# A change to a kernel

A Trainium2 kernel in raw Bass. Each change is traced through the code before it is run; then its result is given, and at the end why.

## The inputs

From the reference program:

~~~python
D_MODEL = 1024
BATCH = 1
SEQ = 1024
DEPTH = 1
PLE_DIM = 256
N_HEADS = 16
N_KV_HEADS = 2
HEAD_DIM = 64
GROUP = N_HEADS // N_KV_HEADS
ATTN_WIDTH = N_HEADS * HEAD_DIM
KV_WIDTH = N_KV_HEADS * HEAD_DIM
CONV_WIDTH = D_MODEL
CONV_KERNEL = 31
WINDOW = 128
BLOCK = 128
ROPE_DIM = HEAD_DIM // 4
ROPE_THETA = 500000.0
N_BRANCH = 2
EPS = 1e-6
MAX_POS_OFFSET = 1024
COL_SIZES = (CONV_WIDTH, CONV_WIDTH, CONV_WIDTH,
             ATTN_WIDTH, KV_WIDTH, KV_WIDTH, ATTN_WIDTH,
             D_MODEL, D_MODEL)
IN_WIDTH = sum(COL_SIZES)
kernel_name = "hybrid_conformer_conv_swa_sink_gated_merge"
_drawn_inputs = setup_inputs
def setup_inputs(seed: int = 0) -> dict:
    key = jax.random.key(seed)
    ks = jax.random.split(key, 20)
    f32 = jnp.float32
    x = jax.random.normal(ks[0], (BATCH, SEQ, D_MODEL), f32)
    p = jax.random.normal(ks[1], (DEPTH, BATCH, SEQ, PLE_DIM), f32)
    offsets = jax.random.randint(ks[2], (BATCH, 1), 0, MAX_POS_OFFSET, dtype=jnp.int32)
    positions = offsets + jnp.arange(SEQ, dtype=jnp.int32)[None, :]
    w_in = jax.random.normal(ks[3], (DEPTH, D_MODEL, IN_WIDTH), f32) * D_MODEL ** -0.5
    ln_pre = 1.0 + 0.05 * jax.random.normal(ks[4], (DEPTH, D_MODEL), f32)
    ln_post = 1.0 + 0.05 * jax.random.normal(ks[5], (DEPTH, D_MODEL), f32)
    w_dw = jax.random.normal(ks[6], (DEPTH, CONV_KERNEL, CONV_WIDTH), f32) * CONV_KERNEL ** -0.5
    b_dw = 0.02 * jax.random.normal(ks[7], (DEPTH, CONV_WIDTH), f32)
    conv_ln_g = 1.0 + 0.05 * jax.random.normal(ks[8], (DEPTH, CONV_WIDTH), f32)
    conv_ln_b = 0.02 * jax.random.normal(ks[9], (DEPTH, CONV_WIDTH), f32)
    w_pw = jax.random.normal(ks[10], (DEPTH, CONV_WIDTH, CONV_WIDTH), f32) * CONV_WIDTH ** -0.5
    sinks = 0.5 * jax.random.normal(ks[11], (DEPTH, N_HEADS), f32)
    w_br_conv = jax.random.normal(ks[12], (DEPTH, CONV_WIDTH, D_MODEL), f32) * CONV_WIDTH ** -0.5
    w_br_attn = jax.random.normal(ks[13], (DEPTH, ATTN_WIDTH, D_MODEL), f32) * ATTN_WIDTH ** -0.5
    w_out = jax.random.normal(ks[14], (DEPTH, D_MODEL, D_MODEL), f32) * D_MODEL ** -0.5
    w_ple_gate = jax.random.normal(ks[15], (DEPTH, D_MODEL, D_MODEL), f32) * D_MODEL ** -0.5
    w_ple_proj = jax.random.normal(ks[16], (DEPTH, PLE_DIM, D_MODEL), f32) * PLE_DIM ** -0.5
    return {"x": x, "p": p, "positions": positions, "w_in": w_in, "ln_pre": ln_pre,
            "ln_post": ln_post, "w_dw": w_dw, "b_dw": b_dw, "conv_ln_g": conv_ln_g,
            "conv_ln_b": conv_ln_b, "w_pw": w_pw, "sinks": sinks, "w_br_conv": w_br_conv,
            "w_br_attn": w_br_attn, "w_out": w_out, "w_ple_gate": w_ple_gate,
            "w_ple_proj": w_ple_proj}
def setup_inputs(seed=0):
    import zlib
    import numpy as np
    out = dict(_drawn_inputs(seed))
    spreads = {}
    factors = {'conv_ln_b': 4.323, 'sinks': 8.0}
    for name, (base, spread) in spreads.items():
        noise = np.random.default_rng([zlib.crc32(name.encode()), seed]).standard_normal(out[name].shape)
        drawn = base * np.exp(spread * noise) if base else spread * noise
        out[name] = __import__('jax').numpy.asarray(drawn.astype(out[name].dtype))
    for name, factor in factors.items():
        out[name] = (out[name] * factor).astype(out[name].dtype)
    return out
~~~

## The kernel

This version passes the check below. Parts that the changes do not touch are left out, as marked.

~~~python
from contextlib import ExitStack
import concourse.bass as bass
from concourse import mybir
F32 = mybir.dt.float32
F32R = mybir.dt.float32r
I32 = mybir.dt.int32
U32 = mybir.dt.uint32
ALU = mybir.AluOpType
ACT = mybir.ActivationFunctionType
AX_X = mybir.AxisListType.X
P = 128
D = 1024
S = 1024
KT = D // P
HALF = 512
PLE_KT = 2
TAPS = 31
PAD = TAPS - 1
HEADS = 16
NB = S // P
HD = 64
SUB = 32
EPS = 1e-6
SCALE = HD ** -0.5
ROT = 16
END_PARTS = (slice(512, 768), slice(768, 1024))
END_BANKS = (slice(0, 256), slice(768, 1024))
LAST_PARTS = (slice(0, 128), slice(128, 256), slice(256, 512), slice(512, 768), slice(768, 1024))
NEG = -3.0e38
MAGIC = 12582912.0
ROOT_SEED = 1597463007.0
ANGLES = S // 16
TWO_PI = (6.28125, 0.0019350051879882812, 3.0199159819567e-07)
Q0 = 4
PLAIN_Q = (3, 7)
C0 = 6
D0 = 14
E0 = 22
H0 = 30
I0 = 46
TILES = 62
WTILES = 46
PAIRS = KT // 2
KP = KT // 2
P1, P2, P6, Q5, P7, Q3, P4 = range(7)
GLU, VAL, GCONV, CGATE, QUERY, KV = range(6)
EARLY = [(GLU, 1), (VAL, 1), (GCONV, 0), (GCONV, 1), (GLU, 2), (VAL, 2), (GCONV, 2), (GCONV, 3), (GLU, 3), (VAL, 3)]
EARLY += [(QUERY, i) for i in range(3)] + [(CGATE, i) for i in range(PAIRS)] + [(KV, 0)]
ORDER = (P1, Q5, P6, P2, P7, Q3, P4)
PLACE = {n: idx for idx, n in enumerate(ORDER)}
EARLY_PRODUCTS = 7 * len(EARLY)
EARLY_LAST = EARLY_PRODUCTS - 7
VALUES = {s: c for c, s in enumerate(s for s, (kind, _) in enumerate(EARLY) if kind == VAL)}
READS = {s: 2 if kind in (QUERY, KV) else 4 for s, (kind, _) in enumerate(EARLY) if kind != VAL}
SAME = [s for s, (kind, _) in enumerate(EARLY) if kind in (QUERY, KV)]
# ... lines 56 to 61 stand in the diff
OTHER_TAPS = {P1: 4, Q5: 4, P6: 3, P2: 4, P7: 3, Q3: 2, P4: 4}
VAL_TAPS = {P1: 4, Q5: 3, P6: 3, P2: 3, P7: 1, Q3: 1, P4: 3}
F, G = range(2)
SEQ = [(F, i, n) for i in range(PAIRS) for n in range(7)]
SEQ += [(G, 0, P1), (G, 0, P2), (G, 1, P1), (G, 1, P2)]
SEQ += [(G, i, n) for i in range(2) for n in range(P6, P4 + 1)]
SEQ += [(G, i, n) for i in range(2, PAIRS) for n in range(7)]
AT = {product: b for b, product in enumerate(SEQ)}
PRODUCTS = len(SEQ)
LAST_PAIR = PRODUCTS - 7
KEEPS = {product: c for c, product in enumerate(x for x in SEQ if x[2] in (P1, P6, Q5, P7))}
HIGHS = {part: c for c, part in enumerate((
    ("a11", 0), ("a11", 1), ("a11", 2), ("a22", 0), ("a12", 0), ("s2", 0), ("a11", 3), ("s1", 0), ("s3", 0), ("s4", 0),
    ("a12", 3), ("s2", 3), ("s1", 3), ("s3", 3), ("a22", 3), ("s4", 3)))}
LOWS = {part: c for c, part in enumerate((
    ("a11", 0), ("a11", 1), ("a11", 2), ("a22", 0), ("a12", 0), ("s2", 0), ("a11", 3), ("s1", 0), ("a12", 3), ("s2", 3),
    ("s1", 3), ("s3", 0), ("s3", 3), ("s4", 0), ("a22", 3), ("s4", 3)))}
SUMS = {part: c for c, part in enumerate((
    ("s1", 0), ("s3", 0), ("s2", 0), ("s1", 1), ("s3", 1), ("s2", 1), ("s1", 2), ("s3", 2), ("s2", 2), ("s4", 0),
    ("s1", 3), ("s3", 3), ("s2", 3), ("s4", 3)))}
PLE_STEPS = 2
FIRST = 4 * P
WARM_UP = 12
PLE_FREES = (1, 1, 1, 3, 1, 1, 2, 1)
COL = {name: 8 * j for j, name in enumerate(("ln_pre", "ln_post", "ln_g", "ln_b", "b_dw"))}
COL_TAPS = 40
COL_INV = COL_TAPS + KT * TAPS
NCOL = COL_INV + 1
def build(nc, dram):
    with ExitStack() as ctx:
        def sem(name):
            return ctx.enter_context(nc.semaphore(name))
        KB = 1024
        start = (nc.sbuf_base + 31) // 32 * 32
        RA, RB, RC, RD, RE = (start + 32 * KB * j for j in range(5))
        W = start + 160 * KB
        GB = W + 24 * KB
        def at(name, shape, dt, offset):
            return nc.alloc_sbuf_tensor_at(name, [P] + shape, dt, offset=offset)
        h_hi = at("h_hi", [KT, S], F32R, RA)
        h_lo = at("h_lo", [KT, S], F32R, RB)
        ple_out = at("ple_out", [KT, S], F32, RB)
        conv = at("conv", [KT, S], F32, RC)
        qo = at("qo", [KT, S], F32, RD)
        x_rows = at("x_rows", [NB, D], F32, RA)
# ... lines 107 to 118 left out
        rtmp = at("rtmp", [S], F32, RE + 4 * KB)
        probs = [at(f"probs{g}", [HEADS // 2, P], F32, RE + KB * (0, 12)[g]) for g in range(2)]
        packs = [at(f"pack{n}", [S], F32, RE + KB * (0, 12)[n]) for n in range(2)]
        pt_all = at("pt_all", [2, HEADS // 2, HD], F32, GB + 12 * KB)
        pt_prev = at("pt_prev", [HEADS // 2, HD], F32, RE + 4 * KB)
# ... lines 124 to 202 left out
        q_loaded = sem("q_loaded")
# ... lines 204 to 210 left out
        spilled = [sem("spilled0"), sem("spilled1")]
        ple_spilled = [sem(f"ple_spilled{k}") for k in range(KT)]
        gate_loaded = [sem("gate_loaded0"), sem("gate_loaded1")]
        vec = sem("vec")
# ... lines 215 to 274 left out
        early_made = sem("early_made")
# ... lines 276 to 305 left out
        GATES, PLE, MERGED, WSUM, TRIG = dram["gates"], dram["ple"], dram["merged"], dram["w_sums"], dram["trig"]
# ... lines 307 to 314 left out
        def score_banks(jp):
            return psb[:, 2 * jp:2 * jp + 2, :].rearrange("p b (h k) -> p (b h) k", h=2)
# ... lines 317 to 325 left out
        def turn_place(p, side, jp):
            if p == LAST_P:
                return 2 + side, jp * QUARTER
            if side == 0:
                return whole_bank(p), jp * QUARTER
            return bank_pair(p).start + jp, 0
        def four(g, jp):
            return slice(8 * g + 4 * jp, 8 * g + 4 * jp + 4)
# ... lines 334 to 383 left out
        def part_raw(name, rows):
            if name == "s1":
                return psg_banks[:, rows, :]
            first = slice(rows.start + (KP if name in ("a12", "a22", "s4") else 0), rows.stop + (KP if name in ("a12", "a22", "s4") else 0))
            return y_raw[:, first, upper if name in ("a11", "a12", "s2", "s4") else lower]
        def part_split(name, rows):
            if name == "a11":
                return a11_hi[:, rows, :], a11_lo[:, rows, :]
            if name in ("a12", "a22"):
                at_c = {"a22": 0, "a12": 1}[name]
                return c_hi[:, at_c, rows, :], c_lo[:, at_c, rows, :]
            at_s = {"s2": 0, "s1": 1, "s3": 2, "s4": 3}[name]
            return s_hi[:, at_s, rows, :], s_lo[:, at_s, rows, :]
# ... lines 397 to 408 left out
        def early_slot(b):
            r = b % 6 if b < EARLY_LAST else 3 + (b - EARLY_LAST + 2) % 3
            return 2 * r if r < 3 else 2 * (r - 3) + 1
        def early_slot_before(b):
            return b - 6 if b <= EARLY_LAST else b - 3
        def from_early_slot(eng, b):
            if b < 6:
                eng.wait_ge(tile_done, Q0 - 1 + KT + (b >= 3))
            else:
                eng.wait_ge(early_made, early_slot_before(b) + 1)
# ... lines 419 to 427 left out
        def early_source(s, n):
            return early_block(s, {P1: 0, P2: 2, Q5: 0, P6: 0, P7: 1, Q3: 3, P4: 2}[n])
# ... lines 430 to 447 left out
        def ring_free(eng, s, row):
            if s - 1 in VALUES:
                eng.wait_ge(u_made, 4 * VALUES[s - 1] + 4)
            elif s - 1 in SPILLS:
                eng.wait_ge(spilled[row], 16 * SPILLED[s - 1])
# ... lines 453 to 457 left out
        def _(sp):
# ... lines 459 to 464 left out
                sp.dma_start(PLE[:, t, :], ple_out[:, t, :]).then_inc(ple_spilled[t], 16)
            sp.dma_start(wp_raw[:, 0, 0:FIRST], WALL[:, 0, 0:FIRST]).then_inc(w_first_loaded, 16)
            sp.dma_start(p_raw[:, 0, 0:HALF], PT[:, 0, 0:HALF]).then_inc(p_loaded[0], 16)
            sp.dma_start(p_raw[:, 0, HALF:], PT[:, 0, HALF:]).then_inc(p_loaded[1], 16)
            sp.dma_start(wp_raw[:, 0, FIRST:], WALL[:, 0, FIRST:]).then_inc(wp_loaded[0], 16)
            sp.dma_start(p_raw[:, 1, :], PT[:, 1, :]).then_inc(p_loaded[2], 16)
            for c in range(NB):
                if c == 2:
                    sp.dma_start(wp_raw[:, 1, :], WALL[:, 1, :]).then_inc(wp_loaded[1], 16)
                if c == 4:
                    sp.dma_start(ident[:], CONST[:, 0, :]).then_inc(ident_loaded, 16)
                sp.dma_start(x_rows[:, c, :], XR[:, c, :]).then_inc(row_loaded[c], 16)
            load_weights(PLE_STEPS, 0)
            load_weights(PLE_STEPS + 1, 1)
            sp.dma_start(cols[:], COLS).then_inc(consts_loaded, 16)
            for k in range(KT):
                sp.dma_start(conv[:, k, :], XT[:, k, :]).then_inc(x_loaded[k], 16)
                spill_ple(k)
            load_weights(PLE_STEPS + 2, 0, PLE_STEPS + 1)
            load_weights(PLE_STEPS + 3, 1, PLE_STEPS + 2)
            sp.dma_start(upper_q[:], CONST[:, 2, :]).then_inc(masks_loaded, 16)
            sp.dma_start(sinks[:], SINKS).then_inc(masks_loaded, 16)
            for s in range(len(EARLY)):
                if s >= 2:
                    sp.wait_ge(early_split_lo, 7 * (s - 1))
                if s == 2:
                    sp.wait_ge(early_s_ready, 4)
                    sp.dma_start(angles[:, 0, :].bitcast(I32), POS).then_inc(pos_loaded, 16)
                if s == 7:
                    sp.wait_ge(trig_ready, 2)
                    for n, source in enumerate((2, 3, 4)):
                        sp.dma_start(TRIG[n], angles[:, source, :]).then_inc(pos_loaded, 16)
                if s == 8:
                    sp.wait_ge(pos_loaded, TRIG_STORED)
                    for n, (first, last) in enumerate(((0, 1), (1, 3))):
                        count = 8 * (last - first)
                        rows = TRIG[first:last].rearrange("n (f c) a -> (n f) (c a)", f=8).rearrange("(a r) s -> a r s", a=1)
                        sp.dma_start(TABLES[n], rows.to_broadcast([P // count, count, S])).then_inc(pos_loaded, 16)
                if s % 2 == 0:
                    sp.dma_start(early_raw[:, 0:4, :], WPAIR[:, :, s, :]).then_inc(early_loaded[0], 16)
                else:
                    sp.dma_start(early_raw[:, 4:7, :], WPAIR[:, 0:3, s, :]).then_inc(early_loaded[1], 16)
                    sp.dma_start(early_rest[:], WPAIR[:, 3, s, :]).then_inc(early_loaded[1], 16)
            def load_tile(t):
                load_weights(t + PLE_STEPS, t % 2, t + 1)
# ... lines 510 to 519 stand in the diff
                        first = 32 * (1 - n) + 32 * j + ROT * par
                        sp.dma_start(qo[par * HD:par * HD + ROT, 4 * n + j, :], packs[n][first:first + ROT, :]).then_inc(unpacked[n], 16)
            sp.wait_ge(early_made, EARLY_LAST)
            load_tile(Q0)
            sp.wait_ge(early_split_lo, EARLY_LAST)
# ... lines 525 to 542 stand in the diff
            sp.wait_ge(conv_done, KT)
            sp.dma_start(mixed[:], CONST[:, 1, :]).then_inc(masks_loaded, 16)
            unpack(0)
            with sp.Fori(C0 // 2 + 1, H0 // 2) as i:
                for j in range(2):
                    load_weights(i * 2 + (PLE_STEPS + j), j, i * 2 + (j + 1))
            def load_block(b):
                g, i, n = SEQ[b]
                if b >= 7:
                    sp.wait_ge(pair_lo, b - 6)
                if n in (P1, P2, Q3):
                    source = WPAIR[:, {P1: 0, P2: 2, Q3: 3}[n], len(EARLY) + PAIRS * g + i, :]
                else:
                    sp.wait_ge(sums_made, 128 * (g + 1))
                    source = WSUM[:, {Q5: 0, P6: 1, P7: 2, P4: 3}[n], PAIRS * g + i, :]
                sp.dma_start(block_raw[:, b % 7, :], source).then_inc(block_loaded[b % 7], 16)
            def load_merged(i):
                for j in range(2):
                    sp.dma_start(merged[i][:, j, :], MERGED[:, i + KP * j, :]).then_inc(merged_loaded, 16)
            sp.wait_ge(tile_done, E0 + KT)
            for b in range(PRODUCTS):
                load_block(b)
                if b == AT[G, 0, P4] + 3:
                    sp.wait_ge(merged_spilled[0], 16 * (KT // 2))
                    sp.wait_ge(merged_spilled[1], 16 * (KT // 2))
                    sp.wait_ge(product_made, AT[F, 3, P4] + 1)
                    load_merged(0)
                    load_merged(1)
                if b == AT[G, 2, Q5]:
                    sp.wait_ge(part_lo, len(LOWS))
                    load_merged(2)
                    load_merged(3)
            sp.wait_ge(product_made, LAST_PAIR)
            load_tile(H0)
            sp.wait_ge(pair_lo, LAST_PAIR + 2)
            sp.dma_start(w_second[:], WALL[:, H0 + 1 + PLE_STEPS, :]).then_inc(w_loaded[1], 16)
            with sp.Fori(1, KT // 2) as i:
                for j in range(2):
                    load_weights(i * 2 + (H0 + PLE_STEPS + j), j, i * 2 + (H0 + j + 1))
            for first, tiles in ((H0 + KT, H0), (I0, H0 + KT), (I0 + KT, H0 + KT)):
                with sp.Fori(0, KT // 2) as i:
                    for j in range(2):
                        load_weights(i * 2 + (tiles + PLE_STEPS + j), j, i * 2 + (first + j + 1))
            def store(h, m):
                sp.wait_ge(out_ready[h], m + 1)
# ... lines 588 to 599 left out
        def _(pe):
# ... lines 601 to 640 left out
            def pairs(first, last, rhs_hi, rhs_lo, ready=None, halves=(0, 1)):
                with pe.Fori(first // 2, last // 2) as i:
# ... lines 643 to 741 left out
            def early_product(s, n):
                b = 7 * s + PLACE[n]
                onto = n in (P2, P6, P7, Q3, P4)
                if n in (P1, P2, P4):
                    rows, half = {P1: (slice(0, KP), upper), P2: (slice(KP, KT), upper), P4: (slice(KP, KT), lower)}[n]
                    a_hi, a_lo = h_hi[:, rows, half], h_lo[:, rows, half]
                else:
                    at_s = {P6: 0, Q5: 1, P7: 2, Q3: 3}[n]
                    a_hi, a_lo = early_hi[:, at_s, :, :], early_lo[:, at_s, :, :]
                bank = early_bank(s, n)
                pe.wait_ge(early_split_lo, b + 1)
                if s == 0 and n == P1:
                    pe.wait_ge(ps_free[0], Q0 // 2 + 4)
                if s == 0 and n == Q5:
                    pe.wait_ge(ps_free[1], Q0 // 2 + 4)
                if s == 0 and n in (Q5, P6, P7, Q3):
                    pe.wait_ge(early_s_ready, {Q5: 1, P6: 3, P7: 3, Q3: 4}[n])
                if s >= 2 and n == P1:
                    main_read(pe, s - 2)
                if s >= 1 and n == Q5:
                    pe.wait_ge(early_read, early_read_by(s - 1, 2))
                if n == P4:
                    pe.wait_ge(early_read, early_read_by(s, 1))
                elif onto:
                    pe.wait_ge(early_kept, kept_at(s, {P2: P1, P6: P1, P7: P6, Q3: Q5}[n]))
                at_w = early_slot(b)
                for k in range(KP):
                    for m, (w, r) in enumerate(((0, a_hi), (1, a_hi), (0, a_lo))):
                        mm = nc.tensor.matmul(bank, pair_w[:, at_w, w, k * P:(k + 1) * P], r[:, k, :],
                                              start=(not onto and k == 0 and m == 0), stop=(k == KP - 1 and m == 2),
                                              skip_group_check=onto)
                mm.then_inc(early_made, 1)
            first_pair()
            tile(1, 0, h_hi, h_lo)
            tile(1, 1, h_hi, h_lo)
            for s in range(len(EARLY)):
                for n in ORDER:
                    early_product(s, n)
            def turn_values(k):
                if k != 3:
                    return
                pe.wait_ge(early_read, early_read_by(len(EARLY) - 1, 2))
                main_read(pe, len(EARLY) - 1)
                for c in range(NB):
                    mm = nc.tensor.transpose(psg[:, 1, c * P:(c + 1) * P], v_t[:, c * P:(c + 1) * P], ident[:])
                mm.then_inc(v_turned, 1)
            first_read(pe, len(EARLY) - 1)
            main_read(pe, len(EARLY) - 2)
            tile(Q0 // 2, 0, h_hi, h_lo, beside=turn_values)
            pe.wait_ge(v_ready, 4)
            tile(Q0 // 2, 1, h_hi, h_lo)
            def scores(p, jp):
                n, g = divmod(p, 2)
                i = 2 * p + jp
# ... lines 796 to 803 stand in the diff
                    pe.wait_ge(last_roped, 2)
                if p == 3 and jp == 0:
                    pe.wait_ge(last_roped, 3)
                if p == 5 and jp == 0:
                    pe.wait_ge(last_roped, 4)
                if p == 9 and jp == 0:
                    pe.wait_ge(last_roped, 5)
                if p == 13 and jp == 0:
                    pe.wait_ge(last_roped, 6)
                if i == 0:
                    pe.wait_ge(v_ready, 4)
                if 1 <= p <= 2:
                    pe.wait_ge(prev_used, i - 1)
                elif p > 2:
                    pe.wait_ge(scores_read, i - 5)
                for j2 in range(2):
                    for sub in range(1 if n == 0 else P // SUB):
                        for par in range(2):
                            rows = slice(par * HD, par * HD + HD)
                            queries = slice(n * P, (n + 1) * P) if n == 0 else slice(n * P + sub * SUB, n * P + sub * SUB + SUB)
                            out_rows = slice(0, P) if n == 0 else slice(sub * SUB, sub * SUB + SUB)
                            first, width = (P, P) if n == 0 else (sub * SUB, P + SUB)
                            keys = n * P - P + first
                            mm = nc.tensor.matmul(psb[out_rows, 2 * jp + par, j2 * 2 * P + first:j2 * 2 * P + first + width],
                                                  qo[rows, 4 * g + 2 * jp + j2, queries],
                                                  kdup[rows, g, keys:keys + width], start=True, stop=True)
                mm.then_inc(scores_done, 1)
            def turn(p):
                g = p % 2
                pe.wait_ge(probs_ready, 2 * p + 2)
                if p < LAST_P:
                    half_evicted(p)
                else:
                    pe.wait_ge(o_ready, p)
                for jp in range(2):
                    for h in range(4):
                        for side in range(2):
                            queries = slice(side * HD, side * HD + HD)
                            bank, first = turn_place(p, side, jp)
                            mm = nc.tensor.transpose(psg_banks[:, bank, first + h * HD:first + h * HD + HD],
                                                     probs[g][queries, 4 * jp + h, :], ident[queries, queries])
                mm.then_inc(turned, 1)
            def half_evicted(p):
                n, h = divmod(p, 2)
                if h == 0:
# ... lines 849 to 851 left out
            def out_of(p, side, par):
                return psg_banks[par * HD:(par + 1) * HD, bank_pair(p + 1).start + side, QUARTER:HALF]
            def heads_of(turned_rows, par):
                return turned_rows.rearrange("p (jp par j) q -> p par jp (j q)", jp=2, par=2)[:, par]
            def outputs(p):
                n, g = divmod(p, 2)
                gs = slice(g * HD, (g + 1) * HD)
# ... lines 859 to 862 left out
                if n > 0:
                    pe.wait_ge(pt_masked, 2 * p - 2)
                    pe.wait_ge(vstep_ready, 2 if n <= 2 else 4 if n <= NB // 2 else 7)
                    for side in range(2):
                        rows = slice(side * HD, side * HD + HD)
                        for par in range(2):
                            nc.tensor.matmul(out_of(p, side, par), vstep[rows, n - 1, gs], heads_of(pt_prev[rows], par),
                                             start=True, stop=False)
                pe.wait_ge(pt_copied, 2 * p + 2)
                for side in range(2):
                    for par in range(2):
                        mm = nc.tensor.matmul(out_of(p, side, par), vmix[:, n, gs], heads_of(pt_all[:, side], par),
# ... lines 875 to 946 left out
            def seventh(g, i, n):
                b = AT[g, i, n]
                onto = n in (P6, P7, Q3, P4)
                name = {P1: "a11", P2: "a12", P6: "s2", Q5: "s1", P7: "s3", Q3: "s4", P4: "a22"}[n]
# ... lines 951 to 959 left out
                if g == F and i == 0 and n in (P6, Q5, P7, Q3):
                    pe.wait_ge(s_ready, {P6: 1, Q5: 2, P7: 3, Q3: 4}[n])
# ... lines 962 to 977 left out
                if onto:
                    pe.wait_ge(kept_ready, KEEPS[g, i, {P6: P1, P7: P6, Q3: Q5, P4: P7}[n]] + 1)
# ... lines 980 to 1010 left out
        def _(pool):
# ... lines 1012 to 1028 left out
            def early_low(s, n):
                b = 7 * s + PLACE[n]
# ... lines 1031 to 1034 left out
            def early_sum(s, n):
                out, a, b = {Q5: (0, 0, 1), P7: (1, 1, 3), P6: (0, 0, 3), P4: (2, 2, 0)}[n]
                if n == Q5:
                    pool.wait_ge(early_split_lo, 7 * s + PLACE[P1] + 1)
                    from_memory(pool, s)
                elif n == P7:
                    pool.wait_ge(early_summed, 4 * s + 1)
                elif n == P6:
                    pool.wait_ge(early_split_lo, 7 * s + PLACE[Q5] + 1)
                else:
                    pool.wait_ge(early_split_lo, 7 * s + PLACE[P2] + 1)
# ... lines 1046 to 1075 left out
            for s in range(len(EARLY)):
                early_low(s, P1)
                early_sum(s, Q5)
                early_sum(s, P7)
# ... lines 1080 to 1084 left out
                early_low(s, P7)
# ... lines 1086 to 1103 left out
            for g in range(2):
                rows = slice(PAIRS * g, PAIRS * g + PAIRS)
                of_w = slice(len(EARLY) + PAIRS * g, len(EARLY) + PAIRS * g + PAIRS)
                for t, (copied, added) in ((0, (WPAIR[:, 0, of_w], 1)), (1, (WSUM[:, 0, rows], 3)), (3, (WSUM[:, 1, rows], 2)),
# ... lines 1108 to 1110 left out
                    pool.dma_start(WSUM[:, t, rows], copied).then_inc(sums_made, 16)
                    pool.wait_ge(sums_made, 16 * (made + 1))
                    pool.dma_start(WSUM[:, t, rows], WPAIR[:, added, of_w], accum_op=ALU.add).then_inc(sums_made, 16)
# ... lines 1114 to 1118 left out
        def _(act):
# ... lines 1120 to 1132 left out
            def spill(dst, slot):
                act.dma_start(dst, ring[:, slot, :]).then_inc(spilled[slot], 16)
# ... lines 1135 to 1186 left out
            def early_high(b):
# ... lines 1188 to 1191 left out
                else:
                    act.wait_ge(early_summed, 4 * s + {Q5: 1, P7: 2, P6: 3, P4: 4}[n])
                nc.scalar.activation(pair_w[:, early_slot(b), 0, :], early_source(s, n), ACT.Copy).then_inc(early_split_hi, 1)
            def early_keep(s, n):
                act.wait_ge(early_made, 7 * s + PLACE[n] + 1)
# ... lines 1197 to 1206 left out
            def early_tanh_of(s, n):
                row, half = early_quarter(n)
                place = ring[:, row, half]
                if n in (0, 3):
                    act.wait_ge(early_made, 7 * s + PLACE[(P2, P4)[n // 3]] + 1)
# ... lines 1212 to 1218 left out
                elif EARLY[s][0] == CGATE:
# ... lines 1220 to 1222 left out
            def early_spill(s, row):
                kind, i = EARLY[s]
# ... lines 1225 to 1228 left out
                spill(GATES[:, i + KP * row + KT * {CGATE: 1, GCONV: 2, QUERY: 3}[kind], :], row)
                if kind == QUERY:
                    for par in range(2):
                        first = 96 * row + 32 * i + ROT * par
                        act.dma_start(ROTARY[first:first + ROT, :], ring[par * HD:par * HD + ROT, row, :]).then_inc(spilled[row], 16)
            def early_events(s, n):
# ... lines 1235 to 1244 left out
                if n == P4 and s in SPILLS:
# ... lines 1246 to 1249 left out
            for b in range(6, EARLY_PRODUCTS):
# ... lines 1251 to 1257 left out
                if b == EARLY_LAST + 4:
# ... lines 1259 to 1262 left out
            act.wait_ge(early_made, EARLY_PRODUCTS)
            nc.scalar.activation(w_hi[:, 1, :], w_second[:], ACT.Copy).then_inc(w_hi_ready, 1)
            def query_tile(j):
                product_done((Q0 + j) // 2, j % 2)
                settled()
                nc.scalar.activation(qo[:, PLAIN_Q[j], :], psg[:, j % 2, :], ACT.Copy).then_inc(ps_free[j % 2], 1)
            act.wait_ge(early_tanh, READ_BASE[len(EARLY) - 1] + READS[len(EARLY) - 1])
            for g in range(2):
                act.dma_start(packs[0][ROT * g:ROT * g + ROT, :], k_raw[g * HD:g * HD + ROT, :]).then_inc(packed[0], 16)
            for g in range(2):
                for half in range(2):
                    act.dma_start(kdup[half * HD + ROT:(half + 1) * HD, g, :],
                                  k_raw[g * HD + ROT:(g + 1) * HD, :]).then_inc(k_dup, 16)
            act.wait_ge(v_turned, 1)
            turned_values = psg[:, 1, :].rearrange("p (c d) -> p c d", d=P)
            upper_half, lower_half = slice(0, HD), slice(HD, P)
# ... lines 1279 to 1283 left out
            for g in range(2):
                for half in range(2):
                    act.dma_start(kdup[half * HD:half * HD + ROT, g, :], packs[0][ROT * g:ROT * g + ROT, :]).then_inc(k_dup, 16)
# ... lines 1287 to 1289 left out
            def copy_turned(p):
# ... lines 1291 to 1299 left out
                nc.scalar.activation(pt_all[:, 1].rearrange("p (jp h) q -> p jp (h q)", jp=2),
# ... lines 1301 to 1315 left out
            def copy_outputs(p):
# ... lines 1317 to 1320 left out
                nc.scalar.activation(qo[:, 4 * g:4 * g + 4, n * P:(n + 1) * P].rearrange("p m (b q) -> p b m q", b=2),
                                     psg_banks[:, bank_pair(p + 1), QUARTER:HALF].rearrange("p b (m q) -> p b m q", m=4), ACT.Copy).then_inc(o_ready, 1)
            def gate_half(p):
# ... lines 1324 to 1329 left out
                act.wait_ge(spilled[n % 2], (n // 2) * 16 + 16 * SPILL_TOTAL)
                nc.scalar.activation(ring[:, n % 2, half], gate_bank(p), ACT.Tanh, scale=0.5).then_inc((half_free, ps_free[n % 2])[h], 1)
            def spill_gate(n):
                act.wait_ge(half_free, n + 1)
                act.wait_ge(ps_free[n % 2], (C0 + n) // 2 + 5)
                spill(GATES[:, n, :], n % 2)
# ... lines 1336 to 1362 left out
            act.wait_ge(spilled[0], 16 * (SPILL_TOTAL + 4))
            act.wait_ge(spilled[1], 16 * (SPILL_TOTAL + 4))
# ... lines 1365 to 1369 left out
            for m in range(KT):
# ... lines 1371 to 1376 left out
                split_high(o_hi, m, qo[:, m, :])
# ... lines 1378 to 1380 left out
            def load_gate(r, slot, a2):
                act.wait_ge(ps_free[slot], a2 + 4)
                act.dma_start(ring[:, slot, :], GATES[:, r, :]).then_inc(gate_loaded[slot], 16)
# ... lines 1384 to 1405 left out
            def keep(g, i, n):
# ... lines 1407 to 1409 left out
                else:
                    dst = {P1: kept[:, 0, :], P6: kept[:, 1, :], Q5: kept_q5[:], P7: kept[:, 0, :]}[n]
                    if n == P7 and (g, i) != (G, 1):
# ... lines 1413 to 1416 left out
            def load_gates(g, i):
# ... lines 1418 to 1423 left out
                for j in range(2):
                    act.dma_start(ring[:, j, :], GATES[:, KT * (g + 1) + i + KP * j, :]).then_inc(gate_loaded[j], 16)
            def part_high(name, k):
                if name in ("s1", "s2", "s3", "s4"):
                    act.wait_ge(y_summed, SUMS[name, 2 if k == 0 and name != "s4" else k] + 1)
                    act.wait_ge(product_made, AT[F, 3, {"s2": P6, "s1": Q5, "s3": P7, "s4": Q3}[name]] + 1)
# ... lines 1430 to 1433 left out
                rows = rows_of(name, k)
                nc.scalar.activation(part_split(name, rows)[0], part_raw(name, rows), ACT.Copy).then_inc(part_hi, 1)
            def m_high(h, l):
                i = l // 2
                act.wait_ge(product_made, AT[G, 3, (P6, Q5, P7, Q3)[i]] + 1)
# ... lines 1439 to 1475 left out
            for b in range(7, PRODUCTS):
                for g, i, n in made_since(b):
                    if n in (P1, P6, Q5, P7) and AT[g, i, n] > Q5:
# ... lines 1479 to 1492 left out
                    if (g, i, n) == (F, 3, P7):
# ... lines 1494 to 1513 left out
            keep(G, 3, P7)
# ... lines 1515 to 1574 left out
        def _(dve):
# ... lines 1576 to 1755 left out
                    own.step(stt(out_even[:, 1:], even[:, 1:], tap(0), of_even[:, 1:], ALU.mult, ALU.add))
                    yield
                    own.wait()
                    own.step(nc.vector.tensor_tensor(out_odd, of_sum, out_even, ALU.subtract))
                    yield
                    own.wait()
                    own.step(nc.vector.tensor_tensor(out_even[:, 1:], out_even[:, 1:], of_odd[:, 0:HALF - 1], ALU.add))
                    yield
                    own.wait()
                    nc.vector.tensor_tensor(out_odd, out_odd, of_odd, ALU.subtract).then_inc(conv_done, 1)
                    yield
            steps = conv_steps()
            def taps(n):
                for _ in range(n):
                    next(steps, None)
            def early_take(s, n):
                kind, i = EARLY[s]
                row, half = early_quarter(n)
                dve.wait_ge(early_made, 7 * s + PLACE[(P2, P7, Q3, P4)[n]] + 1)
                if kind == VAL:
                    place = conv[:, i + KP * row, half]
                    if i + KP * row == KT - 1:
                        dve.wait_ge(pos_loaded, TABLES_STORED)
                    dve.wait_ge(early_tanh, READ_BASE[s - 1] + READS[s - 1])
                else:
                    place = ring[:, row, half]
                    ring_free(dve, s, row)
                if n in (1, 2):
                    dve.wait_ge(early_kept, kept_at(s, (None, Q5, P6)[n]))
                    a, b = ((kept_q5[:], early_bank(s, P7)), (early_bank(s, Q3), kept[:, 1, :]))[n - 1]
                    nc.vector.tensor_tensor(place, a, b, ALU.subtract).then_inc(early_read, 1)
                    source = place
                else:
                    source = early_bank(s, (P2, P4)[n // 3])
                if kind == VAL:
                    if n in (1, 2):
                        dve.wait_ge(early_read, early_read_by(s, n))
                    stt(place, ring[:, row, half], 1.0, source, ALU.add, ALU.mult).then_inc(u_made, 1)
            swap = [p ^ 8 for p in range(32)]
            def rope(n, rows, columns, loaded):
                t, rotated = packs[n][0:rows, columns], rtmp[0:rows, columns]
                dve.wait_ge(packed[n], loaded)
                dve.wait_ge(pos_loaded, TABLES_LOADED)
                if n == 0:
                    dve.wait_ge(rope_done, 1)
                dve.nop(nofuse=True)
# ... lines 1802 to 1807 stand in the diff
            taps(2)
            plain_input(1)
            taps(2)
            for s, (kind, i) in enumerate(EARLY):
                for n in ORDER:
# ... lines 1813 to 1821 stand in the diff
                        early_take(s, 3)
                    taps((VAL_TAPS if kind == VAL else OTHER_TAPS)[n])
            def rope_in_place(j, columns, before, kept=None, rotated=None):
                dve.wait_ge(ps_free[j % 2], (Q0 + j) // 2 + 5)
                t, rotated = qo[:, PLAIN_Q[j], columns], rtmp[:, columns] if rotated is None else rotated
                kept = work[:, columns] if kept is None else kept
                dve.wait_ge(rope_done, 2)
                if before:
                    dve.wait_ge(last_roped, before)
                own.wait()
                own.step(nc.vector.stream_shuffle(rotated, t, swap))
                own.wait()
                own.step(nc.vector.tensor_tensor(rotated, rotated, sin_t[:, columns], ALU.mult))
                own.step(nc.vector.tensor_tensor(kept, t, cos_t[:, columns], ALU.mult))
                own.wait()
                own.step(nc.vector.tensor_tensor(t[0:ROT], kept[0:ROT], rotated[0:ROT], ALU.add))
# ... lines 1838 to 1843 stand in the diff
                return ap.rearrange("p (a q) -> p a q", a=1).to_broadcast([P, n, P])
            def maxima(p, jp):
                n, g = divmod(p, 2)
                i = 2 * p + jp
                hs = four(g, jp)
                dve.wait_ge(scores_done, i + 1)
                if n == 0:
                    four_scores = probs[g][:, 4 * jp:4 * jp + 4, :]
                    stt(four_scores, heads(upper_q[:], 4), NEG, score_banks(jp)[:, :, P:], ALU.mult, ALU.add).then_inc(prev_used, 1)
                else:
                    four_scores = score_banks(jp)[:, :, P:]
                    nc.vector.copy_predicated(four_scores, heads(upper_q[:].bitcast(U32), 4),
                                              score_banks(jp)[:, :, 0:P]).then_inc(prev_used, 1)
                dve.wait_ge(prev_used, i + 1)
                own.step(nc.vector.tensor_reduce(smax[:, hs], four_scores, AX_X, ALU.max))
            def with_sinks(p):
                g8 = slice(8 * (p % 2), 8 * (p % 2) + 8)
                own.wait()
                own.step(stt(smax[:, g8], smax[:, g8], SCALE, sinks[:, g8], ALU.mult, ALU.max))
                own.wait()
                own.step(nc.vector.tensor_scalar(nmax[:, g8], smax[:, g8], -1.0, None, ALU.mult))
                own.wait()
                nc.vector.tensor_tensor(esink[:, g8], sinks[:, g8], smax[:, g8], ALU.subtract).then_inc(max_ready, 1)
            def normalise(p):
                g = p % 2
                g8 = slice(8 * g, 8 * g + 8)
                dve.wait_ge(exp_done, p + 1)
                own.step(nc.vector.tensor_tensor(denom[:, g8], denom[:, g8], esink[:, g8], ALU.add))
                own.wait()
                own.step(nc.vector.reciprocal(rden[:, g8], denom[:, g8]))
                own.wait()
                for jp in range(2):
                    hs = four(g, jp)
                    four_probs = probs[g][:, 4 * jp:4 * jp + 4, :]
                    nc.vector.tensor_tensor(four_probs, four_probs,
                                            rden[:, hs].rearrange("p (h a) -> p h a", a=1).to_broadcast([P, 4, P]),
                                            ALU.mult).then_inc(probs_ready, 1)
            def mask_turned(p, side):
                if p < 2:
                    return
                rows = slice(side * HD, side * HD + HD)
                dve.wait_ge(pt_copied, 2 * p + 1 + side)
                dve.wait_ge(pv_done, p)
                nc.vector.tensor_tensor(pt_prev[rows], pt_all[rows, side],
                                        mixed[rows, rows].rearrange("p (a q) -> p a q", a=1).to_broadcast([HD, HEADS // 2, HD]),
                                        ALU.mult).then_inc(pt_masked, 1)
            def value_steps(first, last):
                dve.wait_ge(v_ready, 4)
                upper_half, lower_half = slice(0, HD), slice(HD, P)
                mid = min(last, NB - 2)
                nc.vector.tensor_tensor(vstep[upper_half, first:last, :], vmix[upper_half, first:last, :],
                                        vmix[upper_half, first + 1:last + 1, :], ALU.subtract).then_inc(vstep_ready, 1)
                nc.vector.tensor_tensor(vstep[lower_half, first:mid, :], vmix[lower_half, first + 2:mid + 2, :],
                                        vmix[lower_half, first + 1:mid + 1, :], ALU.subtract).then_inc(vstep_ready, 1)
                if last == NB - 1:
                    nc.vector.tensor_tensor(vstep[lower_half, NB - 2, :], v_last[lower_half], vmix[lower_half, NB - 1, :],
                                            ALU.subtract).then_inc(vstep_ready, 1)
            for p in range(2 * NB):
# ... lines 1902 to 1911 left out
                if p == 2:
                    rope_in_place(1, LAST_PARTS[2], 3, rtmp[:, 0:2 * P], rtmp[:, 2 * P:4 * P])
# ... lines 1914 to 1941 left out
            for m in range(KT):
# ... lines 1943 to 1956 left out
                nc.vector.tensor_tensor(qo[:, m, :], qo[:, m, :], tanh_t[:], ALU.mult).then_inc(full_ready, 1)
# ... lines 1958 to 1961 left out
                split_low(o_lo, o_hi, m, qo[:, m, :], m + (KT + 1))
# ... lines 1963 to 1999 left out
            def take(g, i, n):
                gi = PAIRS * g + i
                row, half = ((0, upper), (1, lower), (1, upper), (0, lower))[n]
                dve.wait_ge(product_made, AT[g, i, (P2, P7, Q3, P4)[n]] + 1)
# ... lines 2004 to 2014 left out
                elif n == 1:
                    dve.wait_ge(kept_ready, KEEPS[g, i, P7] + 1)
# ... lines 2017 to 2033 left out
            def y_sum(name, k):
                rows = slice(k, k + 1)
                if name == "s1":
                    dve.wait_ge(y_made, 4 * (k + 1))
                    out, a, b, op = part_raw("s1", rows), part_raw("s3", rows), part_raw("a22", rows), ALU.subtract
                elif name == "s3":
                    out, a, b, op = part_raw("s3", rows), part_raw("a11", rows), part_raw("s3", rows), ALU.subtract
                elif name == "s2":
                    dve.wait_ge(y_summed, SUMS["s1", k] + 1)
                    dve.wait_ge(part_lo, LOWS["a11", k] + 1)
                    out, a, b, op = part_raw("a11", rows), part_raw("s1", rows), part_raw("a11", rows), ALU.subtract
                else:
                    rows = part_rows(k)
                    dve.wait_ge(y_summed, SUMS["s2", 3 if k else 2] + 1)
                    dve.wait_ge(part_lo, LOWS["a12", k] + 1)
                    out, a, b, op = part_raw("s4", rows), part_raw("s4", rows), part_raw("s2", rows), ALU.add
                nc.vector.tensor_tensor(out, a, b, op).then_inc(y_summed, 1)
            def part_low(name, k):
                dve.wait_ge(part_hi, HIGHS[name, k] + 1)
                rows = rows_of(name, k)
                hi, lo = part_split(name, rows)
                nc.vector.tensor_tensor(lo, part_raw(name, rows), hi.bitcast(F32), ALU.subtract).then_inc(part_lo, 1)
# ... lines 2056 to 2091 left out
            for b in range(7, PRODUCTS):
                for g, i, n in made_since(b):
# ... lines 2094 to 2099 left out
                    if n == P7:
# ... lines 2101 to 2228 left out
SHAPES = {"xT": [P, KT, S], "x_rows": [P, NB, D], "pT": [P, PLE_KT, S], "weights": [P, PLE_STEPS + WTILES, KT * P],
          "w_pairs": [P, 4, len(EARLY) + 2 * PAIRS, HALF], "cols": [P, NCOL],
          "masks": [P, 3, P], "positions": [P, ANGLES], "sinks_b": [P, HEADS]}
def kernel(x, p, positions, w_in, ln_pre, ln_post, w_dw, b_dw, conv_ln_g, conv_ln_b,
# ... lines 2233 to 2244 left out
    columns = np.asarray(w_in)[0]
    w_in = k_major(columns)
    val, glu, cgate, q, k, v, agate, gconv, gattn = np.split(w_in, np.cumsum([8, 8, 8, 8, 1, 1, 8, 8]), axis=1)
    first = np.stack([glu[:, 0], val[:, 0], glu[:, KP], val[:, KP]], axis=1)
# ... lines 2249 to 2252 left out
    wide = {GLU: columns[:, D:2 * D], VAL: columns[:, 0:D], GCONV: columns[:, -2 * D:-D], CGATE: columns[:, 2 * D:3 * D],
            QUERY: columns[:, 3 * D:4 * D], KV: columns[:, 4 * D:4 * D + 2 * P]}
    wide = {kind: blocks(w) for kind, w in wide.items()}
    w_pairs = np.concatenate([wide[kind][:, :, i:i + 1] for kind, i in EARLY] +
# ... lines 2257 to 2263 left out
    masks = np.stack([part == free, np.where(part < HD, part > free, part <= free), free > part], axis=1).astype(np.float32)
    order = [2 * (4 * g + 2 * jp + j2) + par for g in range(2) for jp in range(2) for par in range(2) for j2 in range(2)]
# ... lines 2266 to 2275 left out
    dram = {n: nc.dram_tensor(n, SHAPES[n], mybir.dt.from_np(a.dtype), kind="ExternalInput").ap() for n, a in arrays.items()}
    dram["gates"] = nc.dram_tensor("gates", [P, 4 * KT, S], F32, kind="Internal").ap()
    dram["w_sums"] = nc.dram_tensor("w_sums", [P, 4, 2 * PAIRS, HALF], F32, kind="Internal").ap()
    dram["trig"] = nc.dram_tensor("trig", [3, P, ANGLES], F32, kind="Internal").ap()
    dram["tables"] = nc.dram_tensor("tables", [2, P, S], F32, kind="Internal").ap()
    dram["rotary"] = nc.dram_tensor("rotary", [6 * 2 * ROT, S], F32, kind="Internal").ap()
    dram["merged"] = nc.dram_tensor("merged", [P, KT, S], F32, kind="Internal").ap()
    dram["ple"] = nc.dram_tensor("ple", [P, KT, S], F32, kind="Internal").ap()
    dram["outT"] = nc.dram_tensor("outT", [P, KT, S], F32, kind="ExternalOutput").ap()
# ... lines 2285 to 2288 left out
~~~

## The check

Each version is built for the chip and then run in the instruction-level simulator with its race detector on. The run must end, and the outputs must be finite and agree with the reference within bounds. A version can fail by a data race, a semaphore race, a deadlock, NaN or inf, wrong values, a read of memory that it has not written, or a refusal by the build. The simulator fills memory that was never written with NaN and refuses most reads of bytes that still belong to an earlier tile.

## Change 1, to the kernel above

~~~diff
--- before.py
+++ after.py
@@ -56,6 +56,7 @@
 READ_BASE = {s: sum(c for t, c in READS.items() if t < s) for s in READS}
 SPILLS = {s: c for c, s in enumerate(s for s, (kind, _) in enumerate(EARLY) if kind in (GCONV, CGATE, QUERY))}
 SPILLED = {s: sum(3 if EARLY[t][0] == QUERY else 1 for t in SPILLS if t <= s) for s in SPILLS}
+Q_SPILLED = max(SPILLED[t] for t in SPILLS if EARLY[t][0] == QUERY)
 SPILL_TOTAL = max(SPILLED.values())
 CONV_ROWS = (0, 4, 1, 5, 2, 6, 3, 7)
 EARLY_MEANS = {4: 0, 6: 1, 8: 2, 11: 3, 13: 4, 15: 5}
@@ -510,10 +511,10 @@
             def rotary_rows(n):
                 first = 32 * (1 - n)
                 sp.dma_start(packs[n][first:first + 96, :], ROTARY[96 * n:96 * n + 96, :]).then_inc(packed[n], 16)
-            def plain_rows(n, par):
-                rows = slice(par * HD + ROT, par * HD + HD)
-                sp.dma_start(qo[rows, 4 * n:4 * n + 3, :], GATES[rows, 3 * KT + 4 * n:3 * KT + 4 * n + 3, :]).then_inc(q_loaded, 16)
+            def q_rows(first, last):
+                sp.dma_start(qo[:, first:last, :], GATES[:, 3 * KT + first:3 * KT + last, :]).then_inc(q_loaded, 16)
             def unpack(n):
+                sp.wait_ge(q_loaded, 48)
                 sp.wait_ge(rope_done, 2 - n)
                 for j in range(3):
                     for par in range(2):
@@ -525,18 +526,18 @@
             sp.dma_start(w_second[:], WALL[:, Q0 + 1 + PLE_STEPS, :]).then_inc(w_loaded[1], 16)
             sp.wait_ge(pos_loaded, TABLES_STORED)
             sp.dma_start(cos_t[:], TABLES[0]).then_inc(pos_loaded, 16)
-            sp.wait_ge(spilled[0], 16 * SPILL_TOTAL)
-            sp.wait_ge(spilled[1], 16 * SPILL_TOTAL)
+            sp.wait_ge(spilled[0], 16 * Q_SPILLED)
+            sp.wait_ge(spilled[1], 16 * Q_SPILLED)
             sp.wait_ge(early_made, EARLY_LAST + PLACE[Q5] + 1)
             sp.dma_start(sin_t[:], TABLES[1]).then_inc(pos_loaded, 16)
             rotary_rows(1)
             sp.wait_ge(early_made, EARLY_LAST + PLACE[P6] + 1)
             rotary_rows(0)
-            for par in range(2):
-                plain_rows(0, par)
+            q_rows(0, 3)
+            sp.wait_ge(early_made, EARLY_LAST + PLACE[P7] + 1)
+            q_rows(4, 6)
             sp.wait_ge(early_made, EARLY_LAST + PLACE[Q3] + 1)
-            for par in range(2):
-                plain_rows(1, par)
+            q_rows(6, 7)
             load_tile(C0)
             unpack(1)
             load_tile(C0 + 1)
@@ -796,8 +797,8 @@
                 if p == 0 and jp == 0:
                     pe.wait_ge(conv_done, KT)
                     pe.wait_ge(k_dup, 128)
-                    pe.wait_ge(q_loaded, 64)
                     pe.wait_ge(unpacked[0], 96)
+                if p == 0 and jp == 1:
                     pe.wait_ge(last_roped, 1)
                 if p == 1 and jp == 0:
                     pe.wait_ge(unpacked[1], 96)
@@ -1802,6 +1803,8 @@
                 own.step(nc.vector.stream_shuffle(rotated, t, swap))
                 own.wait()
                 own.step(nc.vector.tensor_tensor(rotated, rotated, sin_t[0:rows, columns], ALU.mult))
+            def rope_end(n, rows, columns):
+                t, rotated = packs[n][0:rows, columns], rtmp[0:rows, columns]
                 own.step(nc.vector.tensor_tensor(t, t, cos_t[0:rows, columns], ALU.mult))
                 own.wait()
                 nc.vector.tensor_tensor(t, t, rotated, ALU.add).then_inc(rope_done, 1)
@@ -1813,9 +1816,12 @@
                     if n == P2 and kind == VAL:
                         early_take(s, 0)
                     if n == P7:
+                        if kind == KV:
+                            dve.wait_ge(early_made, 7 * s + PLACE[P6] + 1)
+                            rope(1, 96, slice(0, S), 16)
                         early_take(s, 1)
                         if kind == KV:
-                            rope(1, 96, slice(0, S), 16)
+                            rope_end(1, 96, slice(0, S))
                     if n == Q3:
                         early_take(s, 2)
                     if n == P4 and kind == VAL:
@@ -1838,6 +1844,7 @@
                 nc.vector.tensor_tensor(t[HD:HD + ROT], kept[HD:HD + ROT], rotated[HD:HD + ROT], ALU.add).then_inc(last_roped, 1)
             taps(52 * KT)
             rope(0, P, slice(0, S), 48)
+            rope_end(0, P, slice(0, S))
             rope_in_place(0, slice(0, S), 0)
             dve.wait_ge(masks_loaded, 48)
             def heads(ap, n):
~~~

### Trace

**Step 1. The hunks in order.**
- Constants: `Q_SPILLED` is added, the spill count up to the last QUERY block.
- SP helpers: `plain_rows` (two partition ranges, 48 rows each) becomes `q_rows` (all 128 partitions of `qo` tiles). `unpack` gains `sp.wait_ge(q_loaded, 48)`.
- SP sequence: the `spilled` waits drop from `SPILL_TOTAL` to `Q_SPILLED`. Tiles 0:3 load after P6, 4:6 after P7, 6:7 after Q3.
- PE `scores`: `q_loaded` 64 is removed, and `last_roped` 1 moves from jp 0 to jp 1.
- DVE `rope` is split into `rope` and `rope_end`.
- DVE early loop: for KV, `rope(1)` moves before `early_take(s, 1)` behind an `early_made` P6 wait, and `rope_end` follows the take.
- DVE tail: `rope_end(0, P, ...)` follows `rope(0, ...)`.

**Step 2. Constants by hand.** EARLY has 10 + 3 + 4 + 1 = 18 blocks: QUERY at s = 10, 11, 12, CGATE at 13 to 16, KV at 17. The spills are s = 2, 3, 6, 7 (counts 1 to 4), then 7, 10, 13 for QUERY, then 14 to 17. So `Q_SPILLED` = 13 and `SPILL_TOTAL` = 17. The SP wait becomes 208 instead of 272 on each row.

**Step 3. Can 208 be reached with a QUERY spill still in flight?** The Trainium skill's DMA page warns that two DMAs in flight on one semaphore can fill each other's count. A CGATE spill of s = 13 would have to be in flight beside s = 12's. Its ring row is written first, and `ring_free` does `eng.wait_ge(spilled[row], 16 * SPILLED[s - 1])`, which is 208 for s = 13. `early_take` calls it on DVE for the quarters it takes. ACT's tanh waits are left out. Still, ACT's overwrite of a ring row has to follow the DMA that reads that row, and the count on `spilled[row]` is what reports that DMA's end. Within QUERY, 208 is the sum of all increments to that point, so it means all have landed. The printed lines give no alternative increment.

**Step 4. Is the data read by then complete?** `early_spill` for QUERY writes `GATES[:, i + KP * row + KT * 3]`, i = 0..2, row = 0, 1: tiles 0, 1, 2, 4, 5, 6 in full, and ROTARY on the same semaphore. `q_rows` reads `3 * KT + first` for 0:3, 4:6, 6:7, exactly those six. The rows 0:16 and 64:80, newly read, come from the whole-ring spill. CGATE spills go to other GATES rows. No unwritten DRAM is read.

**Step 5. Memory under `qo`.** `early_hi` is indexed `[:, at_s, :, :]` with 4 × 4 × 512 words, 32 KiB, the size of `qo`; its placement is in left-out lines. The printed guards fit one 8 KiB piece per `at_s`: P6 tiles 0,1; Q5 tiles 2,3; P7 tiles 4,5; Q3 tiles 6,7. ORDER gives places P1 0, Q5 1, P6 2, P2 3, P7 4, Q3 5, P4 6. Tiles 0:3 wait for count `EARLY_LAST` + 3, so Q5 and P6 are done. Tiles 4:6 wait for + 5, P7 done. Tile 6 waits for + 6, Q3 done. MATMULs complete in program order, so these counts mean finished reads. The finer split matches the pieces.

**Step 6. `q_rows` against `unpack`.** Both now write rows 0:16 and 64:80 of the tiles, which is a new write-after-write. Without a wait the DMA queue would not order them. Three q loads give 48, and `unpack` begins with `sp.wait_ge(q_loaded, 48)` before any of its DMAs. Both `unpack(1)` and `unpack(0)` are issued after all three loads, so the wait can be met and needs every increment. The rotated rows land last.

**Step 7. PE without `q_loaded` 64.** The old total of 64 came from four DMAs; 48 is the new total, so keeping 64 would have hung. Is the plain data still ordered? p = 0 waits `unpacked[0]` 96 = 6 × 16; those DMAs were issued after SP saw 48. This carries all six tiles to PE. p = 1 also waits `unpacked[1]` 96.

**Step 8. `last_roped` at jp = 1.** With g = 0, scores read tile `2 * jp + j2`: 0 and 1 at jp 0, 2 and 3 at jp 1. `rope_in_place(0, ...)` touches tile 3 only, first read at jp 1, where the wait now sits. Later waits 2 to 6 stay. Does jp 0 lose some other guard? Its output is psb banks 0 and 1; earlier PSUM reads are behind `main_read`, `first_read`, `early_read` in `turn_values`, and `conv_done` 8 for DVE. DVE's `maxima(0, 0)` overwrites `probs[0]` (on `packs[0]`), but follows `scores_done`, itself behind `unpacked[0]` 96 and `k_dup` 128. It also follows the rope, since `unpack(0)` waits for `rope_done` 2. Closed.

**Step 9. Early `rope(1)`: memory.** It writes `rtmp` at RE + 4 KiB and reads `packs[1]` at RE + 12 KiB. By the same layout the low parts hold P6's operand in 0..8 KiB and Q5's in 8..16 KiB. `packs[1]` is loaded by SP after Q5, as before. `rtmp` needs P6 finished, and the new `early_made, 7 * s + PLACE[P6] + 1` gives that. Could `kept_q5`, read by the following take, lie under `rtmp`? It is written once Q5 is made, while P6's operand may still be in use, so it cannot share those bytes in this layout. The allocation itself is left out.

**Step 10. `rope` split: dependencies.** `rope_end` overwrites `t` with `t * cos`; the shuffle reading `t` was followed by `own.wait()`. Then `own.wait()` covers both products before the add. `early_take(s, 1)` between them touches ring, `kept_q5` and PSUM, not `t` or `rtmp`. For n = 0 the two calls are adjacent and reproduce the old sequence. `rope_done` still counts 1 then 2. Both names have a definition of `t` and `rotated`.

**Step 11. Deadlock question.** DVE now holds take 1 of KV until `packed[1]` 16 and the tables are loaded. PE's P4 waits for take 1. SP's path to `rotary_rows(1)` needs `early_split_lo` at `EARLY_LAST`, spills up to s = 12, and `early_made` through Q5 of KV. PE's Q5 waits on takes of s = 16 only; P6, P2, P7, Q3 wait on kept copies, not take 1. Nothing SP needs for `sin_t` or `rotary_rows(1)` lies behind P4. The lowered spill wait shortens this path. P7 and Q3, needed for the later q loads, also precede P4. No cycle.

**Step 12. Weighing.** Each removed wait has a replacement in a printed line, and the added `q_loaded` target, 48, equals its increment total. The riskiest new access is the full-height `q_rows` write over rows that `unpack` also writes, closed by `sp.wait_ge(q_loaded, 48)`. The residue is the unseen placement of `early_hi`, `early_lo` and `kept_q5`, and ACT's unseen ring wait. The forecast is a pass.

Verdict before the run: it passes the check (chance of passing: 87 in 100).

### Result

The version passed the check. It also gave the right result on a Trainium2 chip.

## Why change 1 passed

A near version failed with a data race:

~~~text
RaceCondition: Single-core race (core 0)
WRITE(rtmp_67) without proper synchronization with prior op READ(early_hi_58) which is PE instruction #1764, but this WRITE is only synchronized with PE instructions through #1756.
Prior Instruction I-2679 :  PE Matmult out=[dt.float32@psg_set+1536:[[2048, 128], [1, 512]]] in=[dt.float32r@early_hi_58_set+1024:[[8192, 128], [1, 512]], dt.float32r@pair_w_103_set+3840:[[6144, 128], [1, 128]]] start_tensor_calc=False stop_tensor_calc=False tile_size=(128, 128) tile_position=(0, 0) 
[cut]
~~~

From that version to this one:

~~~diff
--- before.py
+++ after.py
@@ -1818,4 +1818,5 @@
                     if n == P7:
                         if kind == KV:
+                            dve.wait_ge(early_made, 7 * s + PLACE[P6] + 1)
                             rope(1, 96, slice(0, S), 16)
                         early_take(s, 1)
~~~

The easiest place to break is the moved `rope(1, 96, slice(0, S), 16)`. Before the change it followed `early_take(s, 1)`, whose `early_made` wait on P7 (place 4) also covered P6 (place 2). Moved ahead of the take, it loses that cover. What remains is `packed[1]`, behind SP's wait for Q5 only.

The near version shows the result. The racing read is `early_hi` + 1024 words, which is `at_s` 0, k = 2, P6's operand. The message pairs it with `rtmp`, at `RE + 4 * KB`, so byte 4096 of `early_hi` fits a start at RE. The weight offset 3840 = 3 × 1024 + 512 + 256 is slot 3, w = 1, k = 2, P6's eighth matmul. The DVE write was ordered only through PE #1756, and #1764 is eight later, so #1756 fits Q5's last matmul.

The added `dve.wait_ge(early_made, 7 * s + PLACE[P6] + 1)` covers all twelve matmuls of P6. The rule, from the code and the message, is that a write over a matmul operand must be ordered after that product, as here by a wait for a count raised by that product or a later one. The other new overlap, whole `qo` tiles loaded under later `unpack` writes, is closed by `sp.wait_ge(q_loaded, 48)`; its absence was not run.

The trace in hindsight. The forecast was right. Step 9 decided it: it names `rtmp` at RE + 4 KiB, P6's operand in 0..8 KiB, and the P6 wait as the guard. The message confirms that overlap.

One detail of step 9 is false: it puts the low parts at RE, where the message shows `early_hi`. Its byte ranges and its guard hold all the same. The counts 208, 48, 96 and the places +3, +5, +6 recount correctly.

Step 5 rested on left-out placement. Its guards fit `qo` tiles, but the message puts `early_hi` under `rtmp`, so the array under `qo` is not shown; `early_lo` is a guess. Step 3 rested on ACT's left-out ring wait, step 8 partly on the left-out `main_read` and `first_read`, and step 9 on the unseen place of `kept_q5`. The clean simulator run settles these for the checker, and the chip run gave the right result.

To carry over. When work that writes a reused buffer moves ahead of a call, list the waits inside that call and check which earlier matmul reads of the same bytes they covered. Here the P7 wait inside `early_take(s, 1)` had also protected P6's operand.
